# A change to a kernel

A Trainium2 kernel in raw Bass. Each change is traced through the code before it is run; then its result is given, and at the end why.

## The inputs

From the reference program:

~~~python
D_MODEL = 1024
BATCH = 1
SEQ = 256
DEPTH = 1
MIX_WIDTH = D_MODEL
CONV_CH = MIX_WIDTH // 2
RWKV_CH = MIX_WIDTH - CONV_CH
RWKV_HEAD = 64
RWKV_HEADS = RWKV_CH // RWKV_HEAD
CONV_WIDTH = 31
LORA_W = 64
LORA_A = 64
LORA_G = 128
RWKV_PROJ = 3 * RWKV_CH + LORA_W + LORA_A + LORA_G
IN_PROJ = 2 * CONV_CH + RWKV_PROJ
RWKV_SPLITS = [RWKV_CH, 2 * RWKV_CH, 3 * RWKV_CH, 3 * RWKV_CH + LORA_W, 3 * RWKV_CH + LORA_W + LORA_A]
PEER_HEADS = 8
PEER_NKEYS = 128
PEER_EXPERTS = PEER_NKEYS * PEER_NKEYS
PEER_DQ = 256
PEER_TOPK = 16
PEER_CHUNK = 128
RMS_EPS = 1e-6
LN_EPS = 1e-5
GN_EPS = 64e-5
F32 = jnp.float32
HEAD_DIM = 128
DSA_HEADS = 4
MOBA_HEADS = 4
IDX_HEADS = 8
IDX_DIM = 64
DSA_TOPK_MAX = 256
MOBA_BLOCK = 256
MOBA_TOPK = 3
D_FF = -(-8 * D_MODEL // 768) * 256
ROPE_THETA = 10000.0
EPS = 1e-6
NEG = -1e30
DSA_Q_BLOCK = 128
MOBA_Q_BLOCK = 32
DSA_W = DSA_HEADS * HEAD_DIM
MOBA_W = MOBA_HEADS * HEAD_DIM
IN_W = sum(IN_SIZES)
N_MOD = 6
def setup_inputs(seed=0):
    out = dict(first_inputs(seed))
    for name, value in second_inputs(seed + 1).items():
        if name != "x":
            out[name + "_2"] = value
    return out
def setup_inputs(seed=0):
    import zlib
    import numpy as np
    out = dict(_drawn_inputs(seed))
    spreads = {}
    factors = {'norm_mix_g': 4.509,
     'conv_dw_b': 5.268,
     'conv_ln_w': 6.759,
     'conv_ln_b': 6.914,
     'rwkv_w2': 2.905,
     'rwkv_a0': 4.147,
     'rwkv_k_k': 3.416,
     'rwkv_k_a': 3.591,
     'rwkv_gn_w': 7.424,
     'rwkv_gn_b': 7.369,
     'norm_ffn_g': 8.0,
     'g_mix_norm_2': 5.077,
     'g_ffn_norm_2': 4.07,
     'g_q_dsa_2': 8.0,
     'g_k_dsa_2': 8.0,
     'g_q_moba_2': 8.0,
     'g_k_moba_2': 8.0}
    for name, (base, spread) in spreads.items():
        noise = np.random.default_rng([zlib.crc32(name.encode()), seed]).standard_normal(out[name].shape)
        drawn = base * np.exp(spread * noise) if base else spread * noise
        out[name] = __import__('jax').numpy.asarray(drawn.astype(out[name].dtype))
    for name, factor in factors.items():
        out[name] = (out[name] * factor).astype(out[name].dtype)
    return out
~~~

## The kernel

This version passes the check below. Parts that the changes do not touch are left out, as marked.

~~~python
from contextlib import ExitStack
import numpy as np
import concourse.bass as bass
from concourse import mybir
ALU = mybir.AluOpType
ACT = mybir.ActivationFunctionType
F32 = mybir.dt.float32
U32 = mybir.dt.uint32
F32R = mybir.dt.float32r
AX_X = mybir.AxisListType.X
P = 128
D = 1024
KT = D // P
T = 256
TT = T // P
# ... lines 16 to 50 left out
SLOTS = {}
_n = 0
for _name, _w in [("ada", 4), ("w_in", 6), ("ada2", 2), ("lora", 1), ("ada3", 6), ("mod2", 12), ("w_out", 2),
                  ("w_q", 4),
                  ("w_in2", 10), ("rope", 1), ("gates", 2), ("w_br", 2), ("w_out2", 2), ("w_gu", 11), ("w_down", 8)]:
    SLOTS[_name] = (_n, _w)
# ... lines 57 to 96 left out
def build(nc, xT_in, vecs_in, consts_in, slots_in, experts_in, out):
    with ExitStack() as ctx:
# ... lines 99 to 102 left out
        psum = [ctx.enter_context(nc.psum_tensor(f"bank{i}", [P, 512], F32)) for i in range(8)]
# ... lines 104 to 106 left out
        uT = sb("uT", [P, KT, T])
# ... lines 108 to 123 left out
        def area(at, *shape, rounded=False):
            n = int(np.prod(shape))
            assert at + n <= ARENA, (at, shape)
            a = arena[:, at:at + n]
            if rounded:
                a = nc.alloc_sbuf_tensor_at(f"rounded{at}", [P, n], F32R, offset=arena_at + 4 * at)[:, :]
            if len(shape) == 1:
                return a
            names = "abcde"[:len(shape)]
            kw = {k: s for k, s in zip(names[1:], shape[1:])}
            return a.rearrange(f"p ({' '.join(names)}) -> p {' '.join(names)}", **kw)
# ... lines 135 to 142 left out
        def slot(n, width=512, kts=KT, rounded=False):
            return (ring_r if rounded else ring)[:, n % RING, 0:kts * width].rearrange("p (k n) -> p k n", k=kts)
        def wait_slot(eng, n):
            eng.wait_ge(slot_loaded[n % RING], 16 * (n // RING + 1))
# ... lines 147 to 153 left out
        def after(name, part=None):
            o, w = SLOTS[name]
# ... lines 156 to 172 left out
        GV = [(0, SLOTS[n][0] + i) for n in ("ada", "ada2", "ada3") for i in range(SLOTS[n][1])]
        GV += [(1, SLOTS["mod2"][0] + i) for i in range(12)]
# ... lines 175 to 179 left out
        def pe_mod_row(pe, q):
# ... lines 181 to 186 left out
            for k in range(KT):
                g = 32 * (k % 4)
                ins = pe.matmul(psum[row_bank(q)][g:g + 32, :], csil[:, which, k, :], slot(n)[:, k, :],
# ... lines 190 to 217 left out
        def act_squares(act, ready):
            for k in range(KT):
                ready(k)
                act.activation(uT[:, k, :], xT[:, k, :], ACT.Square).then_inc(nm_sq, 1)
        def pe_sum_squares(pe):
            for k in range(KT):
                pe.wait_ge(nm_sq, KT * norms[0] + k + 1)
                ins = pe.matmul(psum[0][:, 0:T], ones, uT[:, k, :], start=(k == 0), stop=(k == KT - 1))
            ins.then_inc(nm_ms, 1)
        class Norm:
# ... lines 228 to 235 left out
            def act(self, act, split, rooted=False):
                if not rooted:
                    self.act_rstd(act)
                split.act_hi(act, 0)
                for k in range(KT + 2):
                    if k < KT:
                        act.wait_ge(nm_n, KT * self.n + k + 1)
                        act.activation(uT[:, k, :], uT[:, k, :], ACT.Identity,
# ... lines 244 to 248 left out
                for i in range(1, LEAD):
                    split.act_hi(act, i)
            def dve(self, dve, split):
                dve.wait_ge(nm_rstd, 2 * self.n + 2)
                for k in range(KT):
                    dve.scalar_tensor_tensor(uT[:, k, :], xT[:, k, :], self.gains[:, k:k + 1], self.root,
                                             ALU.mult, ALU.mult).then_inc(nm_n, 1)
                    if k == 2:
                        split.dve_lo(dve, 0)
                split.dve_x(dve)
                for i in range(1, LEAD):
                    split.dve_lo(dve, i)
# ... lines 261 to 312 left out
        class Split:
            count = xcount = 0
            def __init__(self, pieces, kts, x, at, mm, buffers=6, x_split=None):
                self.base, self.xbase = Split.count, Split.xcount
                Split.count += len(pieces)
                Split.xcount += 0 if x_split else x.shape[1] // 2
# ... lines 319 to 321 left out
                if x_split:
                    self.xh, self.xl = x_split
                else:
                    n = x.shape[1]
                    self.xh = area(at, n, T, rounded=True)
                    self.xl = area(at + n * T, n, T, rounded=True)
            def weights(self, i, rounded=False):
                n, width, col, _ = self.pieces[i]
                return slot(n, width, self.kts, rounded)[:, :, col:col + P]
            def act_x_pair(self, act, k):
                act.copy(self.xh[:, k:k + 2], self.x[:, k:k + 2]).then_inc(split_xhi, 1)
# ... lines 333 to 335 left out
            def dve_x(self, dve):
                for k in range(0, self.x.shape[1], 2):
                    dve.wait_ge(split_xhi, self.xbase + k // 2 + 1)
                    dve.tensor_tensor(self.xl[:, k:k + 2], self.x[:, k:k + 2], self.xh[:, k:k + 2],
                                      ALU.subtract).then_inc(split_xlo, 1)
            def act_hi(self, act, i):
                if i < len(self.pieces):
                    wait_slot(act, self.pieces[i][0])
                    if i >= self.buffers:
                        act.wait_ge(self.mm, self.pieces[i - self.buffers][3] + 1)
                    act.copy(self.hi[:, i % self.buffers], self.weights(i)).then_inc(split_hi, 1)
            def dve_lo(self, dve, i):
                if i < len(self.pieces):
                    dve.wait_ge(split_hi, self.base + i + 1)
                    dve.tensor_tensor(self.weights(i, True), self.weights(i), self.hi[:, i % self.buffers],
                                      ALU.subtract).then_inc(split_lo, 1)
            def act_start(self, act):
                self.act_hi(act, 0)
                self.act_x(act)
                for i in range(1, LEAD):
                    self.act_hi(act, i)
            def dve_start(self, dve):
                self.dve_lo(dve, 0)
                self.dve_x(dve)
                for i in range(1, LEAD):
                    self.dve_lo(dve, i)
            def pe_products(self, pe, i, dst, first_x=0, wait_x=True):
                pe.wait_ge(split_lo, self.base + i + 1)
                hi, lo = self.hi[:, i % self.buffers], self.weights(i, True)
                for k in range(self.kts):
                    if wait_x and k % 2 == 0:
                        pe.wait_ge(split_xlo, self.xbase + (first_x + k) // 2 + 1)
                    xh, xl = self.xh[:, first_x + k, :], self.xl[:, first_x + k, :]
                    pe.matmul(dst, hi[:, k, :], xh, start=(k == 0), stop=False)
                    pe.matmul(dst, hi[:, k, :], xl, start=False, stop=False)
                    ins = pe.matmul(dst, lo[:, k, :], xh, start=False, stop=(k == self.kts - 1))
                return ins
# ... lines 373 to 379 left out
        win = Split([(SLOTS["w_in"][0] + s, 512, col, i) for i, (s, col) in enumerate(w_in_tiles[:SPLIT])],
                    KT, uT, 10496, in_mm)
        with nc.Block() as block:
# ... lines 383 to 390 left out
            def _(pe):
                for i, (s, col) in enumerate(w_in_tiles):
# ... lines 393 to 395 left out
                    if i < SPLIT:
                        ins = win.pe_products(pe, i, dst)
                    else:
                        n = SLOTS["w_in"][0] + s
                        if col == 0:
                            wait_slot(pe, n)
                        for k in range(KT):
                            ins = pe.matmul(dst, slot(n)[:, k, col:col + P], uT[:, k, :], start=(k == 0), stop=(k == KT - 1))
# ... lines 404 to 415 left out
            def _(act):
                s0 = SLOTS["w_in"][0]
                mix_norm.act(act, win, rooted=True)
                for i in range(22):
                    win.act_hi(act, i + LEAD)
# ... lines 421 to 440 left out
            def _(dve):
                v = chain("v", dve, seq_v)
                mix_norm.dve(dve, win)
                for i in range(LEAD, SPLIT):
                    win.dve_lo(dve, i)
# ... lines 446 to 484 left out
        T2, T3, T4 = uT[:, 0:4, :], uT[:, 4:8, :], mixT[:, 4:8, :]
# ... lines 486 to 490 left out
        rw = {x: sem("rw_" + x) for x in ("zero", "xs", "th", "sg", "lora", "sigw", "a", "g", "ld", "L", "D", "sq",
                                          "ss", "nrm", "kap", "bs", "ks", "rs", "rk", "bonus", "gout", "ssmax")}
        with nc.Block() as block:
# ... lines 494 to 508 left out
            def _(dve):
# ... lines 510 to 542 left out
                for ct in range(CT):
                    dve.tensor_tensor(RH[:, ct, :, 0, :], by_chunk(T4)[:, ct], dec[:, ct, :, 0:C], ALU.mult).then_inc(rw["kap"], 1)
                    dve.tensor_tensor(RH[:, ct, :, 1, :], by_chunk(r)[:, ct], dec[:, ct, :, 1:], ALU.mult).then_inc(rw["rs"], 1)
# ... lines 546 to 555 left out
            def _(act):
# ... lines 557 to 586 left out
                act.wait_ge(rw["rs"], CT)
# ... lines 588 to 596 left out
            def _(pe):
                n = SLOTS["lora"][0]
# ... lines 599 to 651 left out
        Ybd = uT[:, :, :].rearrange("p a (d x) -> p (a d) x", d=2).rearrange("p (c e) x -> p c e x", c=NC)
# ... lines 653 to 902 left out
        def residual_block(tag, name, tiles, rhs, gates, load, at, width=512, kts=KT, buffers=6, x_split=None,
                           squares=True):
            mm, ev = sem(tag + "_mm"), sem(tag + "_ev")
            s0 = SLOTS[name][0]
            sp3 = Split([(s0 + s, width, col, i) for i, (s, col) in enumerate(tiles)], kts, rhs, at, mm, buffers,
                        x_split)
            with nc.Block() as block:
# ... lines 910 to 913 left out
                def _(pe):
                    for i in range(len(tiles)):
                        sp3.pe_products(pe, i, psum[i][:, 0:T], wait_x=not x_split).then_inc(mm, 1)
# ... lines 917 to 919 left out
                def _(act):
                    sp3.act_hi(act, 0)
                    if not x_split:
                        sp3.act_x(act)
                    for i in range(1, LEAD):
                        sp3.act_hi(act, i)
                    for i in range(len(tiles)):
                        sp3.act_hi(act, i + LEAD)
                        if squares:
                            act.wait_ge(ev, i + 1)
                            act.activation(uT[:, i, :], xT[:, i, :], ACT.Square).then_inc(nm_sq, 1)
                @block.vector
                def _(dve):
                    sp3.dve_lo(dve, 0)
                    if not x_split:
                        sp3.dve_x(dve)
                    for i in range(1, LEAD):
                        sp3.dve_lo(dve, i)
                    for i, (s, _) in enumerate(tiles):
                        sp3.dve_lo(dve, i + LEAD)
                        dve.wait_ge(mm, i + 1)
                        dve.scalar_tensor_tensor(xT[:, i, :], psum[i][:, 0:T], gates[:, i:i + 1], xT[:, i, :],
# ... lines 942 to 964 left out
        temps = uT[:, :, :].rearrange("p a t -> p (a t)")
# ... lines 966 to 986 left out
        wq = Split([(SLOTS["w_q"][0] + i // 4, 512, (i % 4) * P, i) for i in range(NHP)], KT, uT, 2048, wq_mm,
                   buffers=4)
        def q_tile(i):
            return slot(SLOTS["w_q"][0] + i // 4)[:, 0:TT, (i % 4) * P:(i % 4 + 1) * P]
# ... lines 991 to 997 left out
        with nc.Block() as block:
            @block.sync
            def _(sp):
                sp.dma_start(mixT[:, :, :].rearrange("p a t -> p (a t)"), slots_in[KEYS_AT][:, 0:NHP * NKEYS]
                             ).then_inc(keys_loaded, 16)
                load_slots(sp, after("w_out"), SLOTS["w_in2"][0])
                last = NROW - 1
                sp.wait_ge(row_loaded[last % GRING], 16 * (last // GRING + 1))
                load_slots(sp, SLOTS["w_in2"][0], after("w_q"))
# ... lines 1007 to 1020 left out
            def _(pe):
                def piece(i):
                    if i >= 2:
                        pe.wait_ge(wq_ev, i - 1)
                    wq.pe_products(pe, i, psum[4 + i % 2][:, 0:T]).then_inc(wq_mm, 1)
# ... lines 1026 to 1044 left out
                def out_sums(tt):
                    for k in range(KT):
                        pe.wait_ge(px_sq, KT * tt + k + 1)
                        pe.matmul(psum[0][:, half_tile(tt)], ones, uT[:, k, half_tile(tt)],
# ... lines 1049 to 1053 left out
                for k in range(KT):
                    pe.wait_ge(nm_shift, shifted[0] + k + 1)
                    for tt in range(TT):
                        ins = pe.transpose(psum[2 * tt + k // 4][:, (k % 4) * P:(k % 4 + 1) * P],
                                           uT[:, k, half_tile(tt)], ident)
# ... lines 1059 to 1092 left out
            def _(act):
# ... lines 1094 to 1099 left out
                def squares(tt):
                    for k in range(KT):
                        act.wait_ge(px_out, KT * tt + k + 1)
                        act.activation(uT[:, k, half_tile(tt)], xT[:, k, half_tile(tt)], ACT.Square,
                                       scale=D ** -0.5).then_inc(px_sq, 1)
                ffn_norm.act(act, wq)
                wq.act_hi(act, 3)
# ... lines 1107 to 1112 left out
                wq.act_hi(act, 4)
                wq.act_hi(act, 5)
# ... lines 1115 to 1117 left out
                for h in range(HEADS):
                    for tt in range(TT):
                        for k in range(TOPK):
                            r, n = row_of(h, tt, k), tt * TOPK + k
                            if h < HEADS - 2:
                                if n == 7:
                                    q_out(2 * h + 4)
                                    wq.act_hi(act, 2 * h + 6)
                                if n == 15:
                                    q_out(2 * h + 5)
                                    wq.act_hi(act, 2 * h + 7)
# ... lines 1129 to 1148 left out
            def _(dve):
# ... lines 1150 to 1168 left out
                def key_step(h, s):
                    if s == 0:
                        dve.wait_ge(sc_mm, h + 1)
                        if h % 2:
                            dve.sem_inc(slot_used[(SLOTS["w_q"][0] + h // 2) % RING], 1)
# ... lines 1174 to 1202 left out
                def gates(h):
# ... lines 1204 to 1227 left out
                wq.dve_lo(dve, 3)
# ... lines 1229 to 1238 left out
                wq.dve_lo(dve, 4)
                wq.dve_lo(dve, 5)
                gates(0)
                before = None
                for h in range(HEADS):
                    for tt in range(TT):
                        for k in range(TOPK):
# ... lines 1246 to 1270 left out
                            if n == 18:
                                wq.dve_lo(dve, 2 * h + 6)
                            if n == 22:
                                wq.dve_lo(dve, 2 * h + 7)
                            if n == 24:
                                gates(h + 1)
# ... lines 1277 to 1303 left out
        items += [item("weight", 4, tt, wi[:, tt, :], scale=IDX_SCALE) for tt in range(TT)]
        items += [item("feat", 5, i * P, qk[:, 8 + i, :]) for i in range(4)]
        items += [item("feat", 6, i * P, qk[:, 12 + i, :]) for i in range(4)]
        items += [item("token", 7, tt, vtok[:, 1, tt, :]) for tt in range(TT)]
        items += [item("feat", 8 + i // 4, (i % 4) * P, sgate[:, i, :], ACT.Sigmoid) for i in range(8)]
        i2_mm, i2_ev = sem("i2_mm"), sem("i2_ev")
        i2_feat = [n for n, it in enumerate(items) if it[0] == "feat"]
        wi2 = Split([(SLOTS["w_in2"][0] + items[n][1], 512, items[n][2], n) for n in i2_feat], KT, uT, 11552, i2_mm)
        whi = area(21792, KT, CH, rounded=True)
        tok_hi, tok_lo = sem("tok_hi"), sem("tok_lo")
        TOKENS = (2, 7)
        def act_token(act, s, half):
            n, k = SLOTS["w_in2"][0] + s, slice(4 * half, 4 * half + 4)
            wait_slot(act, n)
            act.copy(whi[:, k, :], slot(n)[:, k, :]).then_inc(tok_hi, 1)
        def dve_token(dve, s, half):
            n, k = SLOTS["w_in2"][0] + s, slice(4 * half, 4 * half + 4)
            dve.wait_ge(tok_hi, 2 * TOKENS.index(s) + half + 1)
            dve.tensor_tensor(slot(n, rounded=True)[:, k, :], slot(n)[:, k, :], whi[:, k, :],
                              ALU.subtract).then_inc(tok_lo, 1)
        with nc.Block() as block:
            @block.sync
            def _(sp):
                load_slots(sp, after("w_q"), after("w_in2"))
            @block.tensor
            def _(pe):
                s0 = SLOTS["w_in2"][0]
                for n, (kind, s, col, *_) in enumerate(items):
                    if n == 0 or items[n - 1][1] != s:
                        wait_slot(pe, s0 + s)
                    if n >= 8:
                        pe.wait_ge(i2_ev, n - 7)
                    bank, w = psum[n % 8], slot(s0 + s)
                    if kind == "feat":
                        wi2.pe_products(pe, i2_feat.index(n), bank[:, 0:T]).then_inc(i2_mm, 1)
                        continue
                    cols = slice(col * P, (col + 1) * P)
                    for k in range(KT):
                        if kind == "weight":
                            ins = pe.matmul(bank[:, 0:HEADS], uT[:, k, cols], w[:, k, P:P + HEADS],
                                            start=(k == 0), stop=(k == KT - 1))
                            continue
                        if k % 4 == 0:
                            pe.wait_ge(tok_lo, 2 * TOKENS.index(s) + k // 4 + 1)
                        xh, xl = wi2.xh[:, k, cols], wi2.xl[:, k, cols]
                        pe.matmul(bank[:, :], xh, whi[:, k, :], start=(k == 0), stop=False)
                        pe.matmul(bank[:, :], xl, whi[:, k, :], start=False, stop=False)
                        ins = pe.matmul(bank[:, :], xh, slot(s0 + s, rounded=True)[:, k, :], start=False, stop=(k == KT - 1))
                    ins.then_inc(i2_mm, 1)
            @block.scalar
            def _(act):
                s0 = SLOTS["w_in2"][0]
                mix2_norm.act(act, wi2, rooted=True)
                for n, (kind, s, col, dst, func, scale) in enumerate(items):
                    if kind == "feat":
                        wi2.act_hi(act, i2_feat.index(n) + LEAD)
                    act.wait_ge(i2_mm, n + 1)
                    if n == len(items) - 1 or items[n + 1][1] != s:
                        act.sem_inc(slot_used[(s0 + s) % RING], 1)
                    width = {"feat": T, "token": CH, "weight": HEADS}[kind]
                    act.activation(dst, psum[n % 8][:, 0:width], func, scale=scale).then_inc(i2_ev, 1)
                    if n in (1, 3):
                        act_token(act, 2, n // 2)
                    if n in (19, 21):
                        act_token(act, 7, (n - 19) // 2)
            @block.vector
            def _(dve):
                mix2_norm.dve(dve, wi2)
                for k in range(KT):
                    dve.scalar_tensor_tensor(xT[:, k, :], xT[:, k, :], vcol("final_g", k), roots[:, 0, :],
                                             ALU.mult, ALU.mult)
                for i in range(LEAD, len(i2_feat)):
                    wi2.dve_lo(dve, i)
                    if i in (4, 6):
                        dve_token(dve, 2, i // 6)
                    if i in (18, 20):
                        dve_token(dve, 7, i // 20)
        if STOP == "w_in2":
            return
        rope = slot(SLOTS["rope"][0], P, 32).rearrange("p k n -> p (k n)")
# ... lines 1384 to 1403 stand in the diff
                if n % 4 == 3:
                    act.sem_inc(slot_used[(SLOTS["gates"][0] + n // 4) % RING], 1)
                act.activation(sgate[:, 8 + n, :], psum[4 + n % 4][:, 0:T], ACT.Sigmoid).then_inc(gt_ev, 1)
        with nc.Block() as block:
            @block.tensor
            def _(pe):
                wait_slot(pe, SLOTS["rope"][0])
                for g in range(GROUPS):
                    bank = psum[g % 4]
                    if 4 <= g < 7:
                        pe.wait_ge(hr["iev"], g - 3)
                    elif 7 <= g < 15:
                        pe.wait_ge(hr["sev"], g - 6)
                    elif g >= 15:
                        pe.wait_ge(hr["rev"], g - 14)
                    if g >= 11:
                        pe.wait_ge(hr["nrm"], 2 * (g - 11) + 2)
                    if 3 <= g < 11:
                        pe.wait_ge(hr["sq"], (g - 3) // 2 + 1)
                    for j in range(2):
                        if g < 3:
                            if 2 * g + j == 5:
                                continue
                            l, r = rot[1], qki[:, 2 * g + j, :]
                        elif g < 11:
                            l, r = ones, rs[:, 2 * (g - 3) + j, :]
                        else:
# ... lines 1431 to 1442 stand in the diff
                                   ACT.Ln, bias=epsc[:, 0:1], scale=1.0 / HD).then_inc(hr["sev"], 1)
                for i in range(8):
# ... lines 1445 to 1451 stand in the diff
                v = chain("v", dve, seq_v)
                def rotate(g, x, n, which, base):
                    dve.wait_ge(hr["mm"], g + 1)
                    t = ro[:, g % 4, 0:n, :]
                    s = [P, n, T]
                    ps = psum[g % 4][:, 0:n * T].rearrange("p (j t) -> p j t", j=n)
                    v(dve.tensor_tensor(t, ps, sin[which].unsqueeze(1).to_broadcast(s), ALU.mult))
                    dve.sem_inc(hr[base], 1)
                    v(dve.tensor_tensor(x, x, cos[which].unsqueeze(1).to_broadcast(s), ALU.mult))
                    dve.tensor_tensor(x, x, t, ALU.add).then_inc(hr["fin"], 1)
# ... lines 1462 to 1481 stand in the diff
            @block.tensor
            def _(pe):
                for n in range(TT * HEADS):
                    tt, h = n // HEADS, n % HEADS
                    s = slice(64 * (h % 2), 64 * (h % 2) + 64)
                    if n >= 4:
                        pe.wait_ge(ix_relu, n - 3)
                    pe.matmul(psum[n % 4][:, 0:width[tt]], qki[s, h // 2, tt * P:(tt + 1) * P],
                              qki[s, 4, 0:width[tt]], start=True, stop=True).then_inc(ix_mm, 1)
                for n in range(4, 8):
                    pe_gate(pe, n)
            @block.scalar
            def _(act):
                for n in range(TT * HEADS):
                    tt = n // HEADS
                    act.wait_ge(ix_mm, n + 1)
                    if n >= 4:
                        act.wait_ge(ix_acc, n - 3)
                    act.activation(relu[:, n % 4, 0:width[tt]], psum[n % 4][:, 0:width[tt]],
                                   ACT.Relu).then_inc(ix_relu, 1)
                act_gates(act, 4, 8)
            @block.vector
            def _(dve):
                for n in range(TT * HEADS):
                    tt, h = n // HEADS, n % HEADS
                    dve.wait_ge(ix_relu, n + 1)
                    if h:
                        dve.wait_ge(ix_acc, n)
                    dst = score[:, tt, 0:width[tt]]
                    prev = causal[:, tt, 0:width[tt]] if h == 0 else dst
                    dve.scalar_tensor_tensor(dst, relu[:, n % 4, 0:width[tt]], wi[:, tt, h:h + 1], prev,
                                             ALU.mult, ALU.add).then_inc(ix_acc, 1)
                dve.wait_ge(ix_acc, TT * HEADS)
                count = 0
                for r in range(DSA_TOPK // 8):
                    for op in range(2):
                        for tt in range(TT):
                            src = score if r == 0 else left
                            if r or op:
                                dve.wait_ge(ix_top, count - TT + 1)
                            if op == 0:
                                ins = dve.max(max8[:, tt, :], src[:, tt, 0:width[tt]])
                            else:
                                ins = dve.match_replace(left[:, tt, 0:width[tt]], max8[:, tt, :],
                                                        src[:, tt, 0:width[tt]], TAKEN)
                            ins.then_inc(ix_top, 1)
                            count += 1
                v = chain("v", dve, seq_v)
                dve.wait_ge(ix_top, count)
                for tt in range(TT):
                    w = slice(0, width[tt])
                    v(dve.tensor_scalar(maskd[:, tt, w], left[:, tt, w], TAKEN / 2, NEG, ALU.is_gt, ALU.mult))
                    v(dve.tensor_tensor(maskd[:, tt, w], maskd[:, tt, w], causal[:, tt, w], ALU.add))
        if STOP == "idx":
            return
        NI = 16
        sm = area(18224, 4, T)
        pT = area(19248, 2, T)
        nmax, psm, rsm = area(19760, NI), area(19776, NI), area(19792, NI)
        at = {x: sem("at_" + x) for x in ("s", "sm", "max", "exp", "rec", "p", "t", "pT", "o", "oT")}
        def what(n):
            b, h, tt = n // 8, n // 2 % 4, n % 2
            return b, h, tt, width[tt]
        with nc.Block() as block:
            @block.sync
            def _(sp):
                load_slots(sp, after("w_in2"), after("gates"))
            @block.tensor
            def _(pe):
                def scores(n):
                    b, h, tt, w = what(n)
                    if n >= 4:
                        pe.wait_ge(at["sm"], n - 3)
                    pe.matmul(psum[n % 4][:, 0:w], qk[:, 8 * b + h, tt * P:(tt + 1) * P], qk[:, 8 * b + 4 + h, 0:w],
                              start=True, stop=True).then_inc(at["s"], 1)
                def flips(n):
                    b, h, tt, w = what(n)
                    pe.wait_ge(at["p"], n + 1)
                    if n >= 2:
                        pe.wait_ge(at["pT"], n - 1)
# ... lines 1562 to 1582 left out
            def _(dve):
                for n in range(NI + 1):
                    if n < NI:
# ... lines 1586 to 1589 left out
                        mask = (causal if b else maskd)[:, tt, 0:w]
# ... lines 1591 to 1602 left out
                dve.sem_inc(slot_used[SLOTS["rope"][0] % RING], 1)
# ... lines 1604 to 1626 left out
        wbr = Split([(SLOTS["w_br"][0] + n // 8, D, (n % 8) * P, n) for n in range(16)], 4, mixT, 19840, br_mm)
        with nc.Block() as block:
            @block.sync
            def _(sp):
                load_slots(sp, after("gates"), after("w_br"))
            @block.tensor
            def _(pe):
                for n in range(16):
                    if n >= 8:
                        pe.wait_ge(br_ev, n - 7)
                    wbr.pe_products(pe, n, psum[n % 8][:, 0:T], 4 * (n // 8)).then_inc(br_mm, 1)
            @block.scalar
            def _(act):
                wbr.act_start(act)
                for n in range(LEAD, 16):
                    wbr.act_hi(act, n)
            @block.vector
            def _(dve):
                s0 = SLOTS["w_br"][0]
                wbr.dve_start(dve)
                for n in range(16):
                    b, m = n // 8, n % 8
                    wbr.dve_lo(dve, n + LEAD)
# ... lines 1650 to 1665 left out
        NGU = SLOTS["w_gu"][1]
        wgu = Split([(SLOTS["w_gu"][0] + n // 4, 512, (n % 4) * P, n) for n in range(4 * NGU)], KT, uT, 5632, gu_mm)
        ffh, ffl = area(15872, FT, T, rounded=True), area(21504, FT, T, rounded=True)
        ff_hi = sem("ff_hi")
        with nc.Block() as block:
# ... lines 1671 to 1674 left out
            def _(pe):
                for n in range(4 * NGU):
# ... lines 1677 to 1682 left out
                    wgu.pe_products(pe, n, psum[n % 8][:, 0:T]).then_inc(gu_mm, 1)
            @block.scalar
            def _(act):
                ffn2_norm.act(act, wgu)
                for m in range(4 * NGU):
                    s, j = m // 4, m % 4
                    wgu.act_hi(act, m + LEAD)
# ... lines 1690 to 1700 left out
            def _(dve):
                ffn2_norm.dve(dve, wgu)
                for m in range(4 * NGU):
                    s, j = m // 4, m % 4
                    wgu.dve_lo(dve, m + LEAD)
                    if j >= 2:
# ... lines 1707 to 1710 left out
                        if j == 3:
                            dve.sem_inc(slot_used[(SLOTS["w_gu"][0] + s) % RING], 1)
# ... lines 1713 to 1719 left out
        residual_block("dn", "w_down", [(i, 0) for i in range(8)], ff, mod2[:, 40:48],
                       (after("w_gu"), NSLOTS), 0, width=P, kts=FT, buffers=4, x_split=(ffh, ffl), squares=False)
# ... lines 1722 to 1728 left out
def kernel(**inputs):
# ... lines 1730 to 1739 left out
    def fill(name, a, width=512):
        s0, n = SLOTS[name]
# ... lines 1742 to 1748 left out
    tiles(SLOTS["w_in"][0] + 5, np.concatenate([wi, np.zeros((D, 256), np.float32)], axis=1))
    s = SLOTS["lora"][0]
# ... lines 1751 to 1758 left out
    s = SLOTS["w_in2"][0]
# ... lines 1760 to 1765 left out
    fill("gates", wi[:, 2120 + 5 * 512:])
    consts, rope = shape_constants()
    slots[SLOTS["rope"][0]] = rope
    tiles(SLOTS["w_br"][0], w["w_br_dsa_2"][0])
    tiles(SLOTS["w_br"][0] + 1, w["w_br_moba_2"][0])
    fill("w_out2", w["w_out_2"][0])
    gu = w["w_gate_up_2"][0]
    for j in range(11):
        tiles(SLOTS["w_gu"][0] + j, np.concatenate([gu[:, j * 256:(j + 1) * 256],
# ... lines 1775 to 1787 left out
~~~

## The check

Each version is built for the chip and then run in the instruction-level simulator with its race detector on. The run must end, and the outputs must be finite and agree with the reference within bounds. A version can fail by a data race, a semaphore race, a deadlock, NaN or inf, wrong values, a read of memory that it has not written, or a refusal by the build. The simulator fills memory that was never written with NaN and refuses most reads of bytes that still belong to an earlier tile.

## Change 1, to the kernel above

~~~diff
--- before.py
+++ after.py
@@ -1384,20 +1384,18 @@
         cos, sin = (rope[:, 0:T], rope[:, 512:512 + T]), (rope[:, T:512], rope[:, 512 + T:1024])
         causal = rope[:, 1024:1536].rearrange("p (t s) -> p t s", t=TT)
         rot = (rope[:, 1536:1664], rope[:, 1664:1792])
-        rs = area(11552, 16, T)
-        ro = area(15648, 4, 2, T)
+        rs = area(21792, 16, T)
+        ro = area(25888, 4, 2, T)
         GROUPS = 19
         hr = {x: sem("hr_" + x) for x in ("sq", "mm", "iev", "sev", "rec", "nrm", "cs", "rev", "fin")}
         gains2 = ("g_q_dsa_2", "g_k_dsa_2", "g_q_moba_2", "g_k_moba_2")
         gt_mm, gt_ev = sem("gt_mm"), sem("gt_ev")
+        wgt = Split([(SLOTS["gates"][0] + n // 4, 512, (n % 4) * P, n) for n in range(8)], KT, uT, 11552, gt_mm,
+                    x_split=(wi2.xh, wi2.xl))
         def pe_gate(pe, n):
-            wait_slot(pe, SLOTS["gates"][0] + n // 4)
             if n >= 4:
                 pe.wait_ge(gt_ev, n - 3)
-            for k in range(KT):
-                ins = pe.matmul(psum[4 + n % 4][:, 0:T], slot(SLOTS["gates"][0] + n // 4)[:, k, (n % 4) * P:(n % 4 + 1) * P],
-                                uT[:, k, :], start=(k == 0), stop=(k == KT - 1))
-            ins.then_inc(gt_mm, 1)
+            wgt.pe_products(pe, n, psum[4 + n % 4][:, 0:T], wait_x=False).then_inc(gt_mm, 1)
         def act_gates(act, first, last):
             for n in range(first, last):
                 act.wait_ge(gt_mm, n + 1)
@@ -1431,12 +1429,14 @@
                             l, r = rot[0], qk[:, 2 * (g - 11) + j, :]
                         ins = pe.matmul(bank[:, j * T:(j + 1) * T], l, r, start=True, stop=True)
                     ins.then_inc(hr["mm"], 1)
-                    if g in (2, 10, 12, 14):
-                        pe_gate(pe, (2, 10, 12, 14).index(g))
+                    if g in (6, 12, 14, 16):
+                        pe_gate(pe, (6, 12, 14, 16).index(g))
             @block.scalar
             def _(act):
                 for i in range(4):
                     act.activation(rs[:, 4 * i:4 * i + 4, :], qk[:, 4 * i:4 * i + 4, :], ACT.Square).then_inc(hr["sq"], 1)
+                    if i in (1, 3):
+                        wgt.act_hi(act, i // 2)
                 for g in range(3, 11):
                     act.wait_ge(hr["mm"], g + 1)
                     act.activation(rs[:, 2 * g - 6:2 * g - 4, :], psum[g % 4][:, :].rearrange("p (j t) -> p j t", j=2),
@@ -1445,7 +1445,13 @@
                     act.wait_ge(hr["sev"], i + 1)
                     act.activation(rs[:, 2 * i:2 * i + 2, :], rs[:, 2 * i:2 * i + 2, :], ACT.Exp,
                                    scale=-0.5).then_inc(hr["rec"], 1)
-                act_gates(act, 0, 4)
+                for n in range(2, 6):
+                    wgt.act_hi(act, n)
+                act_gates(act, 0, 1)
+                wgt.act_hi(act, 6)
+                act_gates(act, 1, 2)
+                wgt.act_hi(act, 7)
+                act_gates(act, 2, 4)
             @block.vector
             def _(dve):
                 wait_slot(dve, SLOTS["rope"][0])
@@ -1462,20 +1468,26 @@
                 for g in range(3):
                     n = 1 if g == 2 else 2
                     rotate(g, qki[:, 2 * g:2 * g + n, :], n, 1, "iev")
+                    if g:
+                        wgt.dve_lo(dve, g - 1)
                 for i in range(8):
                     dve.wait_ge(hr["rec"], i + 1)
                     for j in (2 * i, 2 * i + 1):
                         dve.scalar_tensor_tensor(qk[:, j, :], qk[:, j, :], vcol(gains2[j // 4]), rs[:, j, :],
                                                  ALU.mult, ALU.mult).then_inc(hr["nrm"], 1)
                 for i in range(8):
+                    if i % 2 == 0:
+                        wgt.dve_lo(dve, 2 + i // 2)
                     rotate(11 + i, qk[:, 2 * i:2 * i + 2, :], 2, 0, "rev")
+                wgt.dve_lo(dve, 6)
+                wgt.dve_lo(dve, 7)
         if STOP == "rope":
             return
-        relu = area(0 + 15648, 4, T)
-        score = area(16672, TT, T)
-        left = area(17184, TT, T)
-        max8 = area(17696, TT, 8)
-        maskd = area(17712, TT, T)
+        relu = area(21792, 4, T)
+        score = area(22816, TT, T)
+        left = area(23328, TT, T)
+        max8 = area(23840, TT, 8)
+        maskd = area(23856, TT, T)
         ix_mm, ix_relu, ix_acc, ix_top = sem("ix_mm"), sem("ix_relu"), sem("ix_acc"), sem("ix_top")
         width = [P * (tt + 1) for tt in range(TT)]
         with nc.Block() as block:
~~~

### Trace

1. Hunks in order.
   - Hunk 1: `rs` moves 11552→21792 and `ro` 15648→25888. A new `wgt = Split(...)` has 8 pieces at 11552 with `x_split=(wi2.xh, wi2.xl)`. `pe_gate` loses `wait_slot` and its plain products, and calls `wgt.pe_products` into banks 4 to 7, with `gt_mm`.
   - Hunk 2: gates 0 to 3 are issued after g = 6, 12, 14, 16 instead of 2, 10, 12, 14. ACT gains `act_hi` 0 and 1 among the squares.
   - Hunk 3: ACT gains `act_hi` 2 to 7, interleaved with `act_gates`.
   - Hunk 4: DVE gains `dve_lo` 0 to 7. `relu`, `score`, `left`, `max8` and `maskd` move to 21792 through 24368.

2. Where does `wgt.hi` lie? The line that makes `hi` is among 319-321, which are left out. It stands before `n = x.shape[1]` and before the x_split branch. The "dn" Split (at 0, kts 22, 4 buffers) needs 4*22*128 = 11264 words, and `ffh` starts at 15872. A `hi` placed after 2*22*256 = 11264 would run to 22528 and hit `ffh`, so with x_split it must start near `at`. With `hi` first for `wi2`, it takes 6*8*128 = 6144 words: 11552..17696. Then xh is 17696..19744 and xl 19744..21792, and `whi` at 21792 begins exactly there. The old `rs` plus `ro` filled 11552..17696, the dead `hi`. So `wgt.hi` reuses `wi2.hi` and leaves xh and xl alone.

3. Do the moved tiles hit live data? `rs` is 16*256 = 4096 words, 21792..25888, exactly the dead `whi`. `ro` is 2048 words, 25888..27936. `whi` was last read by PE in the earlier block, and the new writes are in the next `nc.Block()`. In the idx block `relu` is 21792..22816, `score` to 23328, `left` to 23840, `max8` to 23856, `maskd` to 24368. None enters 11552..21792, where gates 4 to 7 still read `hi`, xh and xl. In attention `sm` starts at 18224 and `nmax`, `psm`, `rsm` end at 19808. They overwrite xh and xl only one block after the last gate, and miss `maskd`. `wbr` at 19840 covers `maskd` in a still later block.

4. Does 27936 fit `ARENA`? The value is in a left-out line. The printed `ffl = area(21504, FT, T...)` ends at 21504 + 22*256 = 27136, so ARENA is at least that. The remaining 800 words (3200 bytes) cannot be totalled from the printed lines. No refusal is shown. `wgt.hi` likely also repeats the tensor name `rounded11552`. The Trainium skill does not say how the builder treats a repeated name, so that stays a small doubt.

5. Do the shared counters stay aligned? `Split.count += len(pieces)` adds 8 after `wi2` and before `wbr`. ACT issues `act_hi` as 0, 1 at i = 1, 3; then 2, 3, 4, 5; then 6; then 7: eight, ascending. DVE issues `dve_lo` 0, 1 at g = 1, 2; 2, 3, 4, 5 at i = 0, 2, 4, 6; then 6 and 7: eight, ascending. `split_hi` therefore ends at base + 8, which is `wbr.base`. With x_split, xcount grows by 0, and `wait_x=False` drops the xlo wait. That is allowed because xl was complete when `wi2`'s products ran.

6. Is a hi buffer overwritten early? Piece 6 uses buffer 0: `act.wait_ge(self.mm, self.pieces[i - self.buffers][3] + 1)` asks gt_mm ≥ 1, which is gate 0's last matmul. Piece 7 asks ≥ 2. Pieces 0 to 5 have distinct buffers. PSUM writes land in issue order on TensorE, so the increment on a gate's last product covers its earlier matmuls' reads too.

7. With `wait_slot(pe, ...)` gone, who orders PE after the load? `act_hi` calls `wait_slot(act, ...)`. DVE waits `split_hi` before it overwrites the slot with the low part, and PE waits `split_lo`. The chain SP→ACT→DVE→PE is complete. Each piece owns its own 128 columns, so the in-place write of piece 1 does not touch piece 0. `slot_used` is raised after gt_mm ≥ 4 and ≥ 8, when all four pieces of a slot have been split and multiplied.

8. Deadlock, first trips. PE runs g = 0..3. g = 4 to 6 wait iev 1 to 3, given by DVE rotates 0 to 2. DVE does rotate 0, rotate 1, lo 0, rotate 2, lo 1. lo 0 needs only ACT's `act_hi(0)` after two squares, and that needs only the loaded gates slot. Then gate 0 after g = 6 needs split_lo base+1: given. ACT's Ln for g = 3 waits mm 4 and has no dependence on gate 0.

9. Middle trips. g = 7..10 wait sev 1..4, from ACT's Ln of g = 3..6; ACT finishes its Ln after g = 10. Exp gives rec 1..8, DVE gives nrm 1..16, so g = 11 and 12 proceed. Gate 1 needs split_lo 2, already given. ACT then copies 2 to 5 without a gt_mm wait. DVE's lo 2 precedes rotate 11. Gate 2 after g = 14 needs lo 2: given. g = 15 waits rev 1, from rotate 11.

10. Last trips. g = 16 waits rev 2, from rotate 12. Gate 3 needs lo 3, which stands before rotate 13 and needs only act_hi 3. rotate 13 needs mm 14, from g = 13, already issued. lo 4 comes before rotate 15 and lo 5 before rotate 17; both hi pieces were copied before `act_gates(act, 0, 1)`. ACT waits gt_mm 1, copies 6, waits gt_mm 2, copies 7, then waits 3 and 4. DVE's lo 6 and 7 follow all rotates, and no rope-block PE instruction needs them. Gates 4 to 7 in the idx block need split_lo 5 to 8 and gt_ev 1 to 4, all produced before that block. No cycle appears.

11. PSUM: rope groups use `psum[g % 4]` and idx scores use `psum[n % 4]`, banks 0 to 3. Gates use 4 to 7. Reuse of bank 4 by gate 4 waits gt_ev 1. So no same-bank overlap arises. In `pe_products` the first matmul alone has start, so the bits are cleared once per group.

12. Legality and values. ACT copies and DVE subtracts SBUF to SBUF, and PE reads SBUF into PSUM. Gates were uT times weights; xh + xl is uT split, so the three products approximate the same sum more closely. Widths are KT = 8 and 512, matching the gates slots and `hi`'s shape.

13. Weighing: the riskiest new access is gates 4 to 7 reading `wi2.xh`/`xl` and `wgt.hi` while idx writes its scratch. `relu = area(21792, 4, T)` closes it, since all scratch now starts where xl ends. The remaining doubt is the hidden ARENA limit and the repeated tensor name; neither shows a fault. The forecast is a pass.

Verdict before the run: it passes the check (chance of passing: 83 in 100).

### Result

The version passed the check.

## Why change 1 passed

A near version read memory that it had not written, or went out of bounds:

~~~text
RuntimeError: Attempt to read data for sbuf tensor rounded19744_8673 (id: 33) accessed memory that's potentially conflicting with
  - arena (line 100, 
~~~

From that version to this one:

~~~diff
--- before.py
+++ after.py
@@ -1484,9 +1484,9 @@
         if STOP == "rope":
             return
-        relu = area(18720, 4, T)
-        score = area(19744, TT, T)
-        left = area(20256, TT, T)
-        max8 = area(20768, TT, 8)
-        maskd = area(20784, TT, T)
+        relu = area(21792, 4, T)
+        score = area(22816, TT, T)
+        left = area(23328, TT, T)
+        max8 = area(23840, TT, 8)
+        maskd = area(23856, TT, T)
         ix_mm, ix_relu, ix_acc, ix_top = sem("ix_mm"), sem("ix_relu"), sem("ix_acc"), sem("ix_top")
         width = [P * (tt + 1) for tt in range(TT)]
~~~

The likeliest break is gates 4 to 7. `pe_gate(pe, n)` for them runs in the idx block, beside that block's scratch writes, and `wgt.pe_products` still reads `wi2.xh` and `wi2.xl`, passed as `x_split=(wi2.xh, wi2.xl)`.

With `wi2` at 11552, its `hi` takes 6*8*128 = 6144 words, `xh` is 17696..19744 and `xl` is 19744..21792. The lines `relu = area(21792, 4, T)` to `maskd = area(23856, TT, T)` start where `xl` ends and finish at 24368, inside the dead `whi`.

The near version differs only there. Its `relu` at 18720..19744 lay on the upper half of `xh`; `score` at 19744, `left`, `max8` and `maskd` lay on `xl` up to 21296. Its message refuses a read of `rounded19744_8673`, conflicting with `arena`. 19744 is the start of `xl`, so the read is likely a gate matmul of `xl` and the write likely `score` or `left`; the printed message is cut before it names the pair.

The deciding rule comes from the code and the message: bytes a later reader still needs must not be reused. Before the change the gates read `uT`, so `maskd` at 17712..18224 could lie on dead `xh`.

On a chip. No chip run of this version is shown, and a pass in the simulator leaves that open.

The trace in hindsight. The forecast was right. Steps 2 and 3 decided it: `xl` ends at 21792 and every idx tile starts at or after that; step 13 named this access. Step 12's "more closely" is unsupported: the removed lines multiplied `uT` by `slot(...)` without `rounded`, while `pe_products` leaves out the product of `lo` and `xl`; the verdict does not rest on it. Step 2 rested on the left-out line that makes `hi`; the name `rounded19744` in the near run bears out its layout, since 11552 + 6144 + 2048 = 19744. Step 4 left two doubts open, the left-out `ARENA` and the repeated name `rounded11552`. The build of this version settles both: 27936 words fit, and the suffix in `rounded19744_8673` suggests that names are made unique. The semaphore counts of steps 5 to 10 recount correctly.

To carry over. When a change makes later instructions read an operand copy that used to be dead by then, compute that copy's word range and check every scratch tile written until its last reader against it.
